# A change to a kernel

A Trainium2 kernel in Tile for eight cores. Each change is traced through the code before it is run; then its result is given, and at the end why.

## The inputs

From the reference program:

~~~python
D_MODEL = 1024
BATCH = 1
SEQ = 2048
DEPTH = 1
D_MIX = 2 * D_MODEL
D_SSD = D_MIX // 2
SSD_HEAD_DIM = 64
SSD_HEADS = D_SSD // SSD_HEAD_DIM
SSD_GROUPS = 2
HEADS_PER_GROUP = SSD_HEADS // SSD_GROUPS
D_STATE = 128
SSD_CONV = 4
CHUNK = 128
D_XBC = D_SSD + 2 * SSD_GROUPS * D_STATE
D_CF = D_MIX - D_SSD
CF_KERNEL = 31
D_FF = 4 * D_MODEL
D_IN_PROJ = D_SSD + D_XBC + SSD_HEADS + 2 * D_CF
EPS = 1e-5
kernel_name = "hymba_style_ssd_conformer_hybrid"
_first_inputs = setup_float32
_narrow_inputs = setup_float32
~~~

The reference program's inputs, by name, type and shape, before any split over the cores:

~~~text
x: bfloat16 [1, 2048, 1024]
c: bfloat16 [1, 1024]
w_ada: bfloat16 [1, 1024, 6144]
b_ada: bfloat16 [1, 6144]
norm_mix_w: bfloat16 [1, 1024]
w_in: bfloat16 [1, 1024, 4624]
conv_ssd_w: bfloat16 [1, 4, 1536]
conv_ssd_b: bfloat16 [1, 1536]
dt_bias: bfloat16 [1, 16]
a_log: bfloat16 [1, 16]
d_skip: bfloat16 [1, 16]
ssd_norm_w: bfloat16 [1, 1024]
conv_cf_w: bfloat16 [1, 31, 1024]
conv_cf_b: bfloat16 [1, 1024]
cf_ln_w: bfloat16 [1, 1024]
cf_ln_b: bfloat16 [1, 1024]
w_out: bfloat16 [1, 2048, 1024]
norm_mlp_w: bfloat16 [1, 1024]
w_mlp1: bfloat16 [1, 1024, 4096]
w_mlp2: bfloat16 [1, 4096, 1024]
norm_final_w: bfloat16 [1024]
~~~

## The kernel

This version passes the check below. Parts that the changes do not touch are left out, as marked.

~~~python
import contextlib
import random
import concourse.bass as bass
import concourse.tile as tile
from concourse import mybir
from concourse.kernels.custom_comms.operand import get_peer_info
from concourse.libnrt import ArmIdentity
F32 = mybir.dt.float32
BF = mybir.dt.bfloat16
AF = mybir.ActivationFunctionType
OP = mybir.AluOpType
AX = mybir.AxisListType
P = 128
D = 1024
KB = 8
T = 256
HALO = 32
TE = T + HALO
SEQ = 2048
DFF = 4096
NH = 16
EPS = 1e-5
GROUPS = [list(range(8))]
C_Z, C_XBC, C_DT, C_A, C_B, C_END = 0, 1024, 2560, 2576, 3600, 4624
def input_shard_spec():
    ax = ("core_a", "core_b", "hbm")
    return {
        "w_ada": (None, ax, None),
        "c": (None, ax),
    }
class Arena:
    def __init__(self, pool, limit):
        self.pool, self.limit, self.specs, self.off = pool, limit, {}, {}
    def want(self, name, shape, dtype, t0, t1, at=None):
        n = 1
        for s in shape[1:]:
            n *= s
        size = (n * mybir.dt.size(dtype) + 31) // 32 * 32
        self.specs[name] = (shape, dtype, t0, t1, size, at)
    def pack(self):
        fixed = [(n, v) for n, v in self.specs.items() if v[5] is not None]
        free = [(n, v) for n, v in self.specs.items() if v[5] is None]
        rng = random.Random(1)
        best = None
        for trial in range(400):
            if trial == 0:
                keys = {n: -v[4] for n, v in free}
            elif trial == 1:
                keys = {n: -v[4] * (v[3] - v[2] + 1) for n, v in free}
            else:
                keys = {n: -v[4] * (v[3] - v[2] + 20) ** rng.choice((0, 0.5, 1)) * rng.uniform(0.4, 1) for n, v in free}
            placed, offs, peak = [], {}, 0
            for name, (_, _, t0, t1, size, at) in fixed + sorted(free, key=lambda kv: keys[kv[0]]):
                off = at
                if off is None:
                    off = 0
                    for o, s, a, b in sorted(placed):
# ... lines 58 to 64 left out
                peak = max(peak, off + size)
            if best is None or peak < best[0]:
                best = (peak, offs)
        assert best[0] <= self.limit, (best[0], self.limit)
        self.off = best[1]
    def __call__(self, name):
        shape, dtype, _, _, _, _ = self.specs[name]
        return self.pool.tile(list(shape), dtype, name=name, tag=name, offset=self.off[name])
def kernel(tc, ins, outs):
    nc = tc.nc
    out = outs[0]
    x, w_in = ins["x"], ins["w_in"]
    V, S, G, PE, SY = nc.vector, nc.scalar, nc.gpsimd, nc.tensor, nc.sync
    with (
        tc.tile_pool(name="big", bufs=1) as big,
        tc.psum_pool(name="pmm", bufs=4) as pmm,
        tc.psum_pool(name="pr", bufs=2) as pr,
        tc.psum_pool(name="pt", bufs=2) as pt,
        tc.tile_pool(name="dram", bufs=1, space=bass.MemoryType.DRAM) as dram,
        contextlib.ExitStack() as stack,
    ):
        stack.enter_context(tc.manual_schedule(engines={mybir.EngineType.SP, mybir.EngineType.Pool, mybir.EngineType.DVE,
                                                       mybir.EngineType.Activation, mybir.EngineType.PE}))
        A = Arena(big, 207 * 1024)
        W = A.want
        W("wxbc", [P, KB, 1552], BF, 0, 39, at=0)
        W("wglu", [P, KB, 2048], BF, 0, 69, at=24832)
        W("wz", [P, KB, 1024], BF, 0, 84, at=24832 + 32768)
        for i in range(8):
            W(f"w1_{i}", [P, KB, 512], BF, 45 if i < 3 else 70 if i < 7 else 85, 139, at=i * 8192)
        W("wo0", [P, 8, 1024], BF, 0, 119, at=74240)
        W("wo1", [P, 8, 1024], BF, 0, 119, at=74240 + 16384)
        for i in range(4):
            W(f"w2_{i}", [P, 4, 1024], BF, 120, 159, at=74240 + i * 8192)
        for i in range(4, 8):
            W(f"w2_{i}", [P, 4, 1024], BF, 105, 159)
        W("identb", [P, P], BF, 0, 200)
        W("identf", [P, P], F32, 0, 200)
        W("onesb", [P, 4], BF, 0, 200)
        W("params", [P, 108], F32, 0, 200)
        W("scw", [P, 48], F32, 0, 13)
        W("hdb", [16, 2], BF, 0, 10)
        W("dskipb", [P, 8], BF, 0, 24)
        W("cin", [P, 1], BF, 0, 5)
        W("warm", [P, 1], F32, 0, 5)
        W("mod", [P, 48], F32, 0, 200)
        W("amix", [P, 8], F32, 0, 200)
        W("amlp", [P, 8], F32, 0, 200)
        W("gmix", [P, D], BF, 70, 130)
        W("gmlp", [P, D], BF, 70, 200)
        W("wf", [P, D], BF, 70, 200)
        W("xt", [P, 2, D], BF, 0, 16)
        W("xr", [P, 2, D], BF, 85, 130)
        W("x2", [P, 2, D], F32, 110, 200)
        W("mhalf", [P, 8], F32, 0, 200)
        W("smallf", [P, 64], F32, 0, 200)
        W("halom", [P, 8], F32, 0, 12)
        W("dskip", [P, 8], F32, 0, 74)
        W("hd", [16, 4], F32, 0, 18)
        W("prow", [56, P], BF, 0, 5)
        W("prowb", [52, P], BF, 0, 24)
        W("prow2", [48, P], BF, 0, 12)
        W("ca", [P, 8], F32, 0, 5)
        W("cab", [P, 2], BF, 0, 30)
        W("wada0", [P, 2048], BF, 0, 8)
        W("wada1", [P, 4096], BF, 0, 24)
        W("mp0", [P, 16], F32, 0, 10)
        W("mp1", [P, 32], F32, 0, 24)
        W("ms0", [16, P], F32, 0, 10)
        W("ms1", [16, 2, P], F32, 0, 24)
        W("mr0", [P, P], F32, 0, 10)
        W("mr1", [P, 2, P], F32, 0, 74)
        W("xh", [HALO, D], BF, 0, 10)
        W("sqj", [P, D], BF, 0, 10)
        W("xs", [P, 2, D], BF, 0, 10)
        W("xsh", [HALO, D], BF, 0, 10)
        W("hT", [P, KB, TE], BF, 10, 84)
        W("dtv", [16, T], F32, 12, 24)
        W("la", [16, T], F32, 12, 24)
        W("acs", [16, T], F32, 12, 24)
        W("wst", [16, T], F32, 12, 24)
        W("onesr", [16, T], F32, 0, 24)
        W("acs3", [80, T], BF, 0, 62)
        W("midb", [16, T], BF, 12, 24)
        W("dgd", [16, 16], F32, 12, 24)
        W("acsr", [16, T], F32, 12, 24)
        W("selc", [80, 16], BF, 0, 62)
        W("tokp", [P, 6, 16], F32, 12, 62)
        W("E", [P, NH, 384], BF, 33, 74)
        for i in range(2):
            W(f"seg{i}", [P, 2, 2, P], F32, 33, 62)
        W("EA", [P, NH, T], BF, 33, 90)
        W("Dt", [P, NH], F32, 12, 30)
        W("dgx", [P, 48, P], BF, 0, 24)
        W("xbT", [P, 12, 260], BF, 15, 24)
        W("xbS", [P, 12, T], BF, 15, 74)
        W("cbm", [P, 2, 384], BF, 25, 74)
        W("trim", [P, P], BF, 0, 30)
        W("btok", [P, 2, 2, P], BF, 25, 30)
        W("xdt", [P, 2, D], BF, 25, 74)
        W("xw", [P, 2, D], BF, 25, 30)
        W("pay", [P, 8, 132], BF, 25, 30)
        W("rcv", [P, 8, 132], BF, 25, 50)
        W("hs", [P, 8, P], F32, 33, 50)
        W("pre", [P, 8, P], BF, 33, 60)
        W("hin", [P, 8, P], BF, 33, 90)
        W("y1", [P, KB, T], BF, 33, 90)
        for i in range(2):
            W(f"th{i}", [P, TE], F32, 33, 69)
        W("uT", [P, KB, TE], BF, 33, 74)
        W("U4", [P, 32, 284], BF, 33, 74)
        W("ccr", [32, D], BF, 0, 18)
        W("sel16", [P, 16], F32, 0, 74)
        W("gmb", [P, 48], BF, 0, 74)
        W("cw", [P, 256], F32, 0, 62)
        W("m32", [P, 32], BF, 0, 62)
        W("cfw", [P, 256, 32], BF, 0, 74)
        W("sz", [P, KB, T], BF, 70, 90)
# ... lines 183 to 206 left out
        W("x2b2", [P, 256], F32, 121, 200)
        for i, n in enumerate((512, 256, 256)):
            W(f"mo1{i}", [P, n], F32, 140, 200)
            W(f"ob1{i}", [P, n], BF, 140, 200)
# ... lines 211 to 214 left out
        def ps(pool, shape, dtype=F32):
            tag = {id(pmm): "mm", id(pr): "r", id(pt): "t"}[id(pool)]
            tp_n[0] += 1
            return pool.tile(list(shape), dtype, tag=tag, name=f"{tag}{tp_n[0]}")
        SYNC = mybir.DependencyInfo(mybir.DependencyClass.Sync, mybir.DependencyReason.DATA)
        bulk_q = []
        def bulk(dst, src):
            ins_ = SY.dma_start(out=dst, in_=src)
            if len(bulk_q) >= 3:
                tc.add_manual_dep(ins_.ins, bulk_q[-3].ins.name, SYNC, reason="paced load")
            bulk_q.append(ins_)
            return ins_
        identf = A("identf")
        G.memset(identf[:], 0.0)
        G.affine_select(out=identf[:], in_=identf[:], compare_op=OP.not_equal, fill=1.0,
                        base=0, pattern=[[-1, P]], channel_multiplier=1)
        identb = A("identb")
        V.tensor_copy(identb[:], identf[:])
        smallf = A("smallf")
        V.memset(smallf[:, 0:4], 1.0)
        halom = A("halom")
        G.memset(halom[:], 1.0)
        G.memset(halom[:, 0:1], 0.0)
        mhalf = A("mhalf")
        G.memset(mhalf[:], -0.5)
        onesb = A("onesb")
        for j, v in enumerate((1.0, 1.0 / 512, 1.0 / D)):
            G.memset(onesb[:, j:j + 1], v)
        onesr = A("onesr")
# ... lines 244 to 251 left out
        sel16 = A("sel16")
        V.tensor_reduce(out=sel16[:], in_=identf[:].rearrange("p (r q) -> p q r", q=16), axis=AX.X, op=OP.add)
        trim = A("trim")
        G.memset(trim[:], 1.0)
        G.affine_select(out=trim[:], in_=trim[:], compare_op=OP.is_ge, fill=0.0,
                        base=0, pattern=[[1, P]], channel_multiplier=-1)
# ... lines 258 to 262 left out
        ca, cin = A("ca"), A("cin")
        SY.dma_start(out=cin[:], in_=ins["c"].rearrange("o k -> k o"), allow_slow_non_contiguous=True)
        pid_s = nc.sync.partition_id()
        pid_v = nc.vector.partition_id()
        wada0, wada1 = A("wada0"), A("wada1")
        S.dma_start(out=wada0[:], in_=ins["w_ada"][0, :, 0:2048])
        prow, prowb, prow2 = A("prow"), A("prowb"), A("prow2")
        r0 = 0
        PO = {}
        prm = []
        for nm, cnt in (("b_ada", 48), ("norm_mix_w", 8), ("norm_mlp_w", 8), ("conv_ssd_b", 12),
                        ("ssd_norm_w", 8), ("conv_cf_b", 8), ("cf_ln_w", 8), ("cf_ln_b", 8)):
            prm.append((nm, r0, cnt))
            PO[nm] = r0
            r0 += cnt
        def load_prm(eng, lst):
            for nm, r, cnt in lst:
                dst = prow[r:r + cnt, :] if r < 56 else prowb[r - 56:r - 56 + cnt, :]
                eng.dma_start(out=dst, in_=ins[nm][0, :].rearrange("(b p) -> b p", p=P))
        warm = A("warm")
        V.memset(warm[:], 0.0)
        S.activation(out=warm[:], in_=warm[:], func=AF.Exp)
        S.activation(out=ca[:, 0:1], in_=cin[:], func=AF.Tanh, scale=0.5)
        xt = A("xt")
        xh = A("xh")
        for t in range(2):
            SY.dma_start(out=xt[:, t, :], in_=x[0, bass.ds(pid_s * T + t * P, P), :])
        SY.dma_start(out=xh[:], in_=x[0, bass.ds((pid_s * T + (SEQ - HALO)) % SEQ, HALO), :])
        ccr = A("ccr")
        V.memset(ccr[0:1, :], 0.0)
        wxbc, wglu, wz = A("wxbc"), A("wglu"), A("wz")
        w3 = w_in[0].rearrange("(kb p) c -> p kb c", p=P)
        SY.dma_start(out=wxbc[:, :, 1536:1552], in_=w3[:, :, C_DT:C_A])
        hd, hdb = A("hd"), A("hdb")
        load_prm(SY, prm[0:2])
        SY.dma_start(out=prow2[:], in_=ins["conv_ssd_w"][0].rearrange("k (b p) -> (k b) p", p=P))
        V.tensor_scalar(out=ca[:, 1:2], in0=ca[:, 0:1], scalar1=0.5, scalar2=0.5, op0=OP.mult, op1=OP.add)
        cab = A("cab")
        V.tensor_tensor(out=cab[:, 0:1], in0=ca[:, 1:2], in1=cin[:], op=OP.mult)
        params = A("params")
        scw = A("scw")
        mod = A("mod")
        def warm_pe(n, cols, pool=pmm):
            pw = ps(pool, [P, 512])
            for _ in range(n):
                PE.matmul(pw[:, 0:cols], lhsT=wada0[:, 0:P], rhs=wada0[:, 0:cols], start=True, stop=True)
        def mod_partial(wt, nblk, mp, ms, between):
            pm = ps(pt, [P, nblk])
            for j in range(nblk):
                PE.matmul(pm[:, j:j + 1], lhsT=wt[:, j * P:(j + 1) * P], rhs=cab[:, 0:1], start=True, stop=True)
            V.tensor_copy(mp[:], pm[:])
            between()
            nh = nblk // 16
            pm2 = ps(pt, [16, nh, P])
            for i in range(nh):
                PE.transpose(pm2[:, i, :], mp[:, i * 16:(i + 1) * 16], identf[:])
            msv = ms[:] if nh == 2 else ms[:].unsqueeze(1)
            return V.tensor_copy(msv, pm2[:])
        @contextlib.contextmanager
        def exchange(dst):
            with tc.collective(replica_groups=GROUPS, shared_outs=[dst], sems=1) as cc:
                def send(src, **kw):
                    inc = cc.remote_dma_broadcast_einops(dst, src, remote_sem=cc.sems[0], **kw)
                    cc.wait_inc(cc.sems[0], inc, acquire=[dst])
                yield send
        def mod_finish(nblk, mr, lo):
            pm3 = ps(pt, [P, nblk])
            for i in range(nblk // 16):
                src = mr[:, i, :] if nblk == 32 else mr[:]
                PE.matmul(pm3[:, i * 16:(i + 1) * 16], lhsT=src, rhs=sel16[:], start=True, stop=True)
            V.tensor_tensor(out=mod[:, lo:lo + nblk], in0=pm3[:], in1=params[:, lo:lo + nblk], op=OP.add)
        mp0, ms0, mr0 = A("mp0"), A("ms0"), A("mr0")
        with exchange(mr0[:]) as send:
            pm = ps(pt, [P, 16])
            for j in range(16):
                PE.matmul(pm[:, j:j + 1], lhsT=wada0[:, j * P:(j + 1) * P], rhs=cab[:, 0:1], start=True, stop=True)
            S.copy(mp0[:], pm[:])
            warm_pe(1, 512)
            pm2 = ps(pt, [16, P])
            PE.transpose(pm2[:], mp0[:], identf[:])
            ms_copy = S.copy(ms0[:], pm2[:])
            warm_pe(1, 512)
            send(ms0[:], repeat="R p f -> S (R p) f")
        first = bulk(wxbc[:, :, 1024:1280], w3[:, :, C_XBC + 1024:C_XBC + 1280])
        tc.add_manual_dep(first.ins, ms_copy.ins.name, SYNC, reason="behind the first exchange")
        bulk(wxbc[:, :, 1280:1536], w3[:, :, C_XBC + 1280:C_XBC + 1536])
        load_prm(SY, prm[3:4])
        for j, nm in enumerate(("dt_bias", "a_log")):
            SY.dma_start(out=hdb[:, j:j + 1], in_=ins[nm][0, :].rearrange("(h o) -> h o", o=1),
                         allow_slow_non_contiguous=True)
        SY.dma_start(out=ccr[1:32, :], in_=ins["conv_cf_w"][0])
        load_prm(SY, prm[2:3] + prm[4:8])
        for q in range(4):
            bulk(wxbc[:, :, q * 256:(q + 1) * 256], w3[:, :, C_XBC + q * 256:C_XBC + (q + 1) * 256])
        for q in range(2):
            bulk(wada1[:, q * 2048:(q + 1) * 2048], ins["w_ada"][0, :, 2048 + q * 2048:4096 + q * 2048])
        dskip, dskipb = A("dskip"), A("dskipb")
        for hh in range(2):
            SY.dma_start(
                out=dskipb[hh * 64:(hh + 1) * 64, :],
                in_=ins["d_skip"][0, :].rearrange("(b h) -> h b", h=2)[hh:hh + 1, :].broadcast_to([64, 8]),
                allow_slow_non_contiguous=True)
        for q in range(4):
            for b, c0 in ((1, C_B), (0, C_A)):
                bulk(wglu[:, :, b * D + q * 256:b * D + (q + 1) * 256], w3[:, :, c0 + q * 256:c0 + (q + 1) * 256])
        for q in range(4):
            bulk(wz[:, :, q * 256:(q + 1) * 256], w3[:, :, q * 256:(q + 1) * 256])
        wo = [A("wo0"), A("wo1")]
        wov = ins["w_out"][0].rearrange("(kb p) c -> p kb c", p=P)
        def load_wo(i):
            for q in range(4):
                bulk(wo[i][:, 2 * q:2 * q + 2, :], wov[:, 8 * i + 2 * q:8 * i + 2 * q + 2, :])
        for q in (1, 0):
            load_wo(q)
        xs, xsh = A("xs"), A("xsh")
        sqj = A("sqj")
        ss = smallf
        def rstd_cols(dst, src, n, p=P):
            V.tensor_scalar(out=dst, in0=src, scalar1=EPS, scalar2=None, op0=OP.add)
            G.tensor_tensor(out=dst, in0=dst, in1=mhalf[0:p, 0:n], op=OP.pow)
        def rstd_sum(dst, a, b):
            V.scalar_tensor_tensor(out=dst, in0=a, scalar=EPS, in1=b, op0=OP.add, op1=OP.add)
            G.tensor_tensor(out=dst, in0=dst, in1=mhalf[:, 0:1], op=OP.pow)
        V.scalar_tensor_tensor(out=sqj[:], in0=xt[:, 0, :], scalar=1.0 / D, in1=xt[:, 0, :], op0=OP.mult, op1=OP.mult,
                               accum_out=ss[:, 0:1])
        S.activation(out=xs[:, 1, :], in_=xt[:, 1, :], func=AF.Square, scale=1.0 / 32, accum_out=ss[:, 1:2])
        rstd_cols(ss[:, 4:5], ss[:, 0:1], 1)
        V.scalar_tensor_tensor(out=sqj[0:HALO, 0:512], in0=xh[:, 0:512], scalar=1.0 / D, in1=xh[:, 0:512],
                               op0=OP.mult, op1=OP.mult, accum_out=ss[0:HALO, 2:3])
        S.activation(out=xsh[:, 512:D], in_=xh[:, 512:D], func=AF.Square, scale=1.0 / 32, accum_out=ss[0:HALO, 3:4])
        G.tensor_scalar(out=ss[:, 5:6], in0=ss[:, 1:2], scalar1=EPS, scalar2=None, op0=OP.add)
        G.tensor_tensor(out=ss[:, 5:6], in0=ss[:, 5:6], in1=mhalf[:, 0:1], op=OP.pow)
        V.tensor_scalar(out=xs[:, 0, :], in0=xt[:, 0, :], scalar1=ss[:, 4:5], scalar2=None, op0=OP.mult)
        V.scalar_tensor_tensor(out=ss[0:HALO, 6:7], in0=ss[0:HALO, 2:3], scalar=EPS, in1=ss[0:HALO, 3:4],
                               op0=OP.add, op1=OP.add)
        G.tensor_tensor(out=ss[0:HALO, 6:7], in0=ss[0:HALO, 6:7], in1=mhalf[0:HALO, 0:1], op=OP.pow)
        V.tensor_scalar(out=xs[:, 1, :], in0=xt[:, 1, :], scalar1=ss[:, 5:6], scalar2=None, op0=OP.mult)
        warm_pe(1, 512)
        pp = ps(pr, [P, 56], BF)
        PE.transpose(pp[:], prow[:], identb[0:56, 0:56])
        V.tensor_copy(params[:, 0:56], pp[:])
        pp2 = ps(pr, [P, 48], BF)
        PE.transpose(pp2[:], prow2[:], identb[0:48, 0:48])
        V.tensor_copy(scw[:], pp2[:])
        dgx = A("dgx")
        def dgx_build(eng, i):
            eng.tensor_tensor(out=dgx[:, 4 * i:4 * i + 4, :], in0=identb[:].unsqueeze(1).broadcast_to([P, 4, P]),
                              in1=scw[:, 4 * i:4 * i + 4].unsqueeze(2).broadcast_to([P, 4, P]), op=OP.mult)
        for i in (2, 5, 8, 11, 0, 3, 6, 9, 1, 4, 7, 10):
            dgx_build(G, i)
        warm_pe(6, 128)
        pxs = [ps(pmm, [P, 2, TE], BF) for _ in range(4)]
        def x_cols(k, t):
            cs = slice(k * P, (k + 1) * P)
            if t < 0:
                PE.transpose(pxs[k // 2][:, k % 2, 0:HALO], xsh[:, cs], identb[0:HALO, 0:HALO])
            else:
                PE.transpose(pxs[k // 2][:, k % 2, HALO + t * P:HALO + (t + 1) * P], xs[:, t, cs], identb[:])
        for k in range(KB):
            x_cols(k, 0)
        V.tensor_scalar(out=xsh[:, 0:512], in0=xh[:, 0:512], scalar1=ss[0:HALO, 6:7], scalar2=None, op0=OP.mult)
        S.activation(out=xsh[:, 512:D], in_=xh[:, 512:D], func=AF.Copy, scale=ss[0:HALO, 6:7])
        for k in range(KB):
            x_cols(k, 1)
        mod_finish(16, mr0, 0)
        for k in range(KB):
            x_cols(k, -1)
        warm_pe(5, 256, pr)
        amix, amlp = A("amix"), A("amlp")
        V.scalar_tensor_tensor(out=amix[:], in0=mod[:, 8:16], scalar=1.0,
                               in1=params[:, PO["norm_mix_w"]:PO["norm_mix_w"] + 8], op0=OP.add, op1=OP.mult)
        hT = A("hT")
        for k in range(KB):
            src = pxs[k // 2][:, k % 2, :]
            if k in (2, 3, 6):
                S.activation(out=hT[:, k, :], in_=src, func=AF.Identity, scale=amix[:, k:k + 1], bias=mod[:, k:k + 1])
            else:
                V.tensor_scalar(out=hT[:, k, :], in0=src, scalar1=amix[:, k:k + 1], scalar2=mod[:, k:k + 1],
                                op0=OP.mult, op1=OP.add)
        V.tensor_scalar(out=hT[:, :, 0:HALO], in0=hT[:, :, 0:HALO], scalar1=halom[:, bass.ds(pid_v, 1)],
                        scalar2=None, op0=OP.mult)
        V.tensor_copy(hd[:, 0:2], hdb[:])
        S.activation(out=hd[:, 2:3], in_=hd[:, 1:2], func=AF.Exp)
        pdt = ps(pt, [16, T])
        for k in range(KB):
            PE.matmul(pdt[:], lhsT=wxbc[:, k, 1536:1552], rhs=hT[:, k, HALO:TE], start=(k == 0), stop=(k == KB - 1))
        dtv, la, acs, wst = (A(n) for n in ("dtv", "la", "acs", "wst"))
        S.activation(out=dtv[:], in_=pdt[:], func=AF.Softplus, bias=hd[:, 0:1])
        V.tensor_scalar(out=la[:], in0=dtv[:], scalar1=hd[:, 2:3], scalar2=-1.0, op0=OP.mult, op1=OP.mult)
        V.tensor_tensor_scan(out=acs[:], data0=onesr[:], data1=la[:], initial=0.0, op0=OP.mult, op1=OP.add)
        acsr, mid = A("acsr"), A("midb")
        Dt, dgd = A("Dt"), A("dgd")
        S.activation(out=wst[:], in_=acs[:], func=AF.Exp, scale=-1.0, bias=acs[:, T - 1:T])
        V.tensor_scalar(out=dgd[:], in0=identf[0:16, 0:16], scalar1=acs[:, T - 1:T], scalar2=None, op0=OP.mult)
        V.tensor_copy(acs3[0:16, :], acs[:])
        V.tensor_tensor(out=acsr[:], in0=acs[:], in1=acs3[0:16, :], op=OP.subtract)
        V.tensor_tensor(out=wst[:], in0=wst[:], in1=dtv[:], op=OP.mult)
        V.tensor_copy(acs3[32:48, :], acsr[:])
        V.tensor_copy(mid[:], acsr[:])
        V.tensor_tensor(out=acs3[64:80, :], in0=acsr[:], in1=mid[:], op=OP.subtract)
        pid_a = nc.scalar.partition_id()
        xbT, xbS = A("xbT"), A("xbS")
        cb0 = PO["conv_ssd_b"]
        tokp = A("tokp")
        def xbc_proj(m):
            pa = ps(pmm, [P, 260])
            for k in range(KB):
                PE.matmul(pa[:], lhsT=wxbc[:, k, m * P:(m + 1) * P], rhs=hT[:, k, 28:TE],
                          start=(k == 0), stop=(k == KB - 1))
            if m % 2:
                S.copy(xbT[:, m, :], pa[:])
            else:
                V.tensor_copy(xbT[:, m, :], pa[:])
        def xbc_conv(m):
            pc = ps(pr, [P, T])
            for k in range(4):
                PE.matmul(pc[:], lhsT=dgx[:, k * 12 + m, :], rhs=xbT[:, m, 1 + k:1 + k + T],
                          start=(k == 0), stop=(k == 3))
            S.activation(out=xbS[:, m, :], in_=pc[:], func=AF.Silu, bias=params[:, cb0 + m:cb0 + m + 1])
        def dt_rows():
            pD = ps(pt, [P, 16])
            PE.matmul(pD[:], lhsT=onesr[:, 0:P], rhs=dgd[:], start=True, stop=True)
            S.activation(out=Dt[:], in_=pD[:], func=AF.Exp)
            ptk = ps(pr, [P, 6, 16])
            for j, src in enumerate((acs, dtv, wst)):
                for t in range(2):
                    PE.transpose(ptk[:, 2 * j + t, :], src[:, t * P:(t + 1) * P], identf[0:16, 0:16])
            V.tensor_scalar(out=tokp[:, 0:2, :], in0=ptk[:, 0:2, :], scalar1=-1.0, scalar2=None, op0=OP.mult)
            V.tensor_copy(tokp[:, 2:6, :], ptk[:, 2:6, :])
        cw = A("cw")
        pcw = ps(pt, [P, 8, 32], BF)
        for b in range(8):
            PE.transpose(pcw[:, b, :], ccr[:, b * P:(b + 1) * P], identb[0:32, 0:32])
        cwq = cw[:].rearrange("p (b q g) -> p b q g", q=4, g=8)
        def cw_copies():
            for s in range(4):
                for q in range(4):
                    V.tensor_copy(cwq[32 * s:32 * s + 32, :, q, :],
                                  pcw[32 * q:32 * q + 32].rearrange("p b (g s) -> p b g s", s=4)[:, :, :, s])
        cfw = A("cfw")
        def cfw_build(lo, hi):
            for h in range(lo, hi):
                G.tensor_tensor(out=cfw[:, h * 16:(h + 1) * 16, :],
                                in0=m32[:].unsqueeze(1).broadcast_to([P, 16, 32]),
                                in1=cw[:, h * 16:(h + 1) * 16].unsqueeze(2).broadcast_to([P, 16, 32]), op=OP.mult)
        xorder = [8, 9, 10, 11] + list(range(8))
        for n_, m in enumerate(xorder):
            xbc_proj(m)
            if n_ == 7:
                cw_copies()
            if n_ == 3:
                dt_rows()
                pp3 = ps(pr, [P, 52], BF)
                PE.transpose(pp3[:], prowb[:], identb[0:52, 0:52])
                V.tensor_copy(params[:, 56:108], pp3[:])
            if n_ >= 4:
                xbc_conv(xorder[n_ - 4])
        mp1, ms1, mr1 = A("mp1"), A("ms1"), A("mr1")
        with exchange(mr1[:]) as send:
            cfw_build(0, 8)
            mod_partial(wada1, 32, mp1, ms1, lambda: xbc_conv(xorder[8]))
            send(ms1[:], repeat="R p h f -> S (R p) h f")
        for m in xorder[9:]:
            xbc_conv(m)
        V.tensor_copy(dskip[:], dskipb[:])
        cbm = A("cbm")
        btok = A("btok")
        pbt = ps(pt, [P, 4, P], BF)
        for g in range(2):
            for t in range(2):
                PE.transpose(pbt[:, 2 * g + t, :], xbS[:, 8 + g, t * P:(t + 1) * P], identb[:])
        V.tensor_copy(btok[:].rearrange("p g t n -> p (g t) n"), pbt[:])
        xdt, xw = A("xdt"), A("xw")
# ... lines 536 to 538 left out
        for t in range(2):
            pxt = ps(pmm, [P, D], BF)
            for b in range(8):
                PE.transpose(pxt[:, b * P:(b + 1) * P], xbS[:, b, t * P:(t + 1) * P], identb[:])
            pxts.append(pxt)
        def xscaled(dst, t, j):
            V.tensor_tensor(out=dst[:, t, :].rearrange("p (h d) -> p h d", d=64),
                            in0=pxts[t][:].rearrange("p (h d) -> p h d", d=64),
                            in1=tokp[:, j + t, :].unsqueeze(2).broadcast_to([P, 16, 64]), op=OP.mult)
        for t in range(2):
            xscaled(xw, t, 4)
        E, EA = A("E"), A("EA")
        segs = [A("seg0"), A("seg1")]
        y1 = A("y1")
        def e_rows(hp):
            pR = ps(pr, [P, 2, T])
            for j in range(2):
                h = 2 * hp + j
                PE.matmul(pR[:, j, :], lhsT=selc[:, h:h + 1].broadcast_to([80, P]), rhs=acs3[:], start=True, stop=True)
            sg = segs[hp % 2]
            for j in range(2):
                h = 2 * hp + j
                for t in range(2):
                    V.tensor_scalar(out=sg[:, j, t, :], in0=pR[:, j, t * P:(t + 1) * P],
                                    scalar1=tokp[:, t, h:h + 1], scalar2=0.0, op0=OP.add, op1=OP.min)
            return pR
        def e_exps(hp, pR):
            S.activation(out=EA[:, 2 * hp:2 * hp + 2, :], in_=pR[:], func=AF.Exp)
            for j in range(2):
                h = 2 * hp + j
                S.activation(out=E[:, h, P:T], in_=pR[:, j, P:T], func=AF.Exp, bias=tokp[:, 0, h:h + 1])
            S.activation(out=E[:, 2 * hp:2 * hp + 2, :].rearrange("p h (b l) -> p h b l", l=P)[:, :, 0:3:2, :],
                         in_=segs[hp % 2][:], func=AF.Exp)
        def y_weights(hp):
            g = hp // 4
            V.tensor_tensor(out=E[:, 2 * hp:2 * hp + 2, :], in0=E[:, 2 * hp:2 * hp + 2, :],
                            in1=cbm[:, g:g + 1, :].broadcast_to([P, 2, 384]), op=OP.mult)
        def y_diag(hp):
            py = ps(pt, [P, T])
            for j in range(2):
                h = 2 * hp + j
                rows = slice(64 * j, 64 * j + 64)
                PE.matmul(py[rows, :], lhsT=xdt[:, 0, h * 64:(h + 1) * 64], rhs=E[:, h, 0:T],
                          start=True, stop=False)
                PE.matmul(py[rows, P:T], lhsT=xdt[:, 1, h * 64:(h + 1) * 64], rhs=E[:, h, T:384],
                          start=False, stop=True)
            V.scalar_tensor_tensor(out=y1[:, hp, :], in0=xbS[:, hp, :], scalar=dskip[:, hp:hp + 1],
                                   in1=py[:], op0=OP.mult, op1=OP.add)
        uT = A("uT")
        ths = [A("th0"), A("th1")]
        U4 = A("U4")
        w1 = {}
        w1v = ins["w_mlp1"][0].rearrange("(kb p) c -> p kb c", p=P)
        ud = [dram.tile([n * P, TE], BF, name=f"ud{b}") for b, n in enumerate((4, 2, 2))]
        def load_w1(idx):
            for i in idx:
                w1[i] = A(f"w1_{i}")
                for h in range(2):
                    bulk(w1[i][:, 4 * h:4 * h + 4, :], w1v[:, 4 * h:4 * h + 4, i * 512:(i + 1) * 512])
        def u4_batch(b, lo, hi):
            SY.dma_start(out=ud[b][:].rearrange("(i p) n -> p i n", p=P), in_=uT[:, lo:hi, :])
            src = ud[b][:].rearrange("(g c) n -> c g n", c=32)
            for s in range(4):
                SY.dma_start(out=U4[32 * s:32 * s + 32, 4 * lo:4 * hi, :], in_=src[:, :, s + 1:s + 285])
        def ssd_scan():
            pre, hs, hin = A("pre"), A("hs"), A("hin")
# ... lines 605 to 607 left out
            for j in range(1, 7):
                for hh in range(2):
                    cs = slice(hh * 64, hh * 64 + 64)
                    V.scalar_tensor_tensor(out=hs[:, j + 1, cs], in0=hs[:, j, cs], scalar=dec[:, j, hh:hh + 1],
                                           in1=rcv[:, j, cs], op0=OP.mult, op1=OP.add)
                G.tensor_copy(pre[:, j, :], hs[:, j, :])
            G.tensor_copy(pre[:, 7, :], hs[:, 7, :])
            with exchange(hin[:]) as send:
                send(pre[:], rearrange="R p S f -> S p R f")
            return hin
        def glu_mm(i):
            pa = ps(pmm, [P, TE])
            pb = ps(pmm, [P, TE])
            for k in range(KB):
                PE.matmul(pb[:], lhsT=wglu[:, k, D + i * P:D + (i + 1) * P], rhs=hT[:, k, :],
                          start=(k == 0), stop=(k == KB - 1))
            for k in range(KB):
                PE.matmul(pa[:], lhsT=wglu[:, k, i * P:(i + 1) * P], rhs=hT[:, k, :],
                          start=(k == 0), stop=(k == KB - 1))
            return pa, pb
        for t in range(2):
            xscaled(xdt, t, 2)
# ... lines 630 to 632 left out
        with exchange(rcv[:]) as send:
            cfw_build(8, 10)
            for g in range(2):
                pS = ps(pr if g else pt, [P, 512])
                for t in range(2):
                    PE.matmul(pS[:], lhsT=btok[:, g, t, :], rhs=xw[:, t, g * 512:(g + 1) * 512],
# ... lines 639 to 642 left out
        for g in range(2):
            pcb = ps(pt, [P, 384])
            Bt, Ct = xbS[:, 8 + g, :], xbS[:, 10 + g, :]
            PE.matmul(pcb[:, 0:T], lhsT=Bt[:, 0:P], rhs=Ct[:], start=True, stop=True)
            PE.matmul(pcb[:, T:384], lhsT=Bt[:, P:T], rhs=Ct[:, P:T], start=True, stop=True)
            V.tensor_tensor(out=cbm[:, g, 0:P], in0=pcb[:, 0:P], in1=trim[:], op=OP.mult)
            V.tensor_copy(cbm[:, g, P:T], pcb[:, P:T])
            V.tensor_tensor(out=cbm[:, g, T:384], in0=pcb[:, T:384], in1=trim[:], op=OP.mult)
        e_exps(0, pR)
        for i in range(8):
            if i:
                pab = glu_mm(i)
            pa, pb = pab
            th = ths[i % 2]
            S.activation(out=th[:], in_=pb[:], func=AF.Tanh, scale=0.5)
            if i < 7:
                pR = e_rows(i + 1)
            V.scalar_tensor_tensor(out=uT[:, i, :], in0=th[:], scalar=1.0, in1=pa[:], op0=OP.add, op1=OP.mult)
            if i < 7:
                e_exps(i + 1, pR)
# ... lines 663 to 672 left out
            if i == 1:
                mod_finish(32, mr1, 16)
                V.scalar_tensor_tensor(out=amlp[:], in0=mod[:, 32:40], scalar=1.0,
                                       in1=params[:, PO["norm_mlp_w"]:PO["norm_mlp_w"] + 8], op0=OP.add, op1=OP.mult)
                V.tensor_copy(gmb[:], mod[:])
            if i >= 2:
                y_diag(i - 2)
        for hp in range(8):
            g = hp // 4
            G.tensor_tensor(out=EA[:, 2 * hp:2 * hp + 2, :], in0=EA[:, 2 * hp:2 * hp + 2, :],
                            in1=xbS[:, 10 + g:11 + g, :].broadcast_to([P, 2, T]), op=OP.mult)
        load_w1(range(3, 7))
        gmix, gmlp, wf = A("gmix"), A("gmlp"), A("wf")
        def gate_row(j):
            dst, col = ((gmix, 16), (gmlp, 40))[j // 2]
            half = j % 2
            pg = ps(pr, [P, 512])
            for b in range(4):
                bb = half * 4 + b
                PE.matmul(pg[:, b * P:(b + 1) * P],
                          lhsT=gmb[:, col + bb:col + bb + 1].broadcast_to([P, P]), rhs=identb[:],
                          start=True, stop=True)
            S.copy(dst[:, half * 512:(half + 1) * 512], pg[:])
        sz, uu = A("sz"), A("uu")
        ccb = PO["conv_cf_b"]
        def z_block(i):
            pz = ps(pmm, [P, T])
            for k in range(KB):
                PE.matmul(pz[:], lhsT=wz[:, k, i * P:(i + 1) * P], rhs=hT[:, k, HALO:TE],
                          start=(k == 0), stop=(k == KB - 1))
            S.activation(out=sz[:, i, :], in_=pz[:], func=AF.Silu)
        def cf_block(i):
            pc = ps(pmm, [P, T])
            for g in range(8):
                for q in range(4):
                    PE.matmul(pc[32 * q:32 * q + 32, :], lhsT=cfw[:, (i * 4 + q) * 8 + g, :],
                              rhs=U4[:, i * 4 + q, 4 * g:4 * g + T], start=(g == 0), stop=(g == 7))
            S.activation(out=uu[:, i, 0, :], in_=pc[:], func=AF.Identity, bias=params[:, ccb + i:ccb + i + 1])
            V.tensor_tensor(out=uu[:, i, 1, :], in0=uu[:, i, 0, :], in1=uu[:, i, 0, :], op=OP.mult)
# ... lines 712 to 714 left out
        def y_off(hp):
            py = ps(pr, [P, T])
            for j in range(2):
                h = 2 * hp + j
                PE.matmul(py[64 * j:64 * j + 64, :], lhsT=hin[:, hp, 64 * j:64 * j + 64], rhs=EA[:, h, :],
                          start=True, stop=True)
            V.tensor_tensor(out=y1[:, hp, :], in0=y1[:, hp, :], in1=py[:], op=OP.add)
            G.tensor_tensor(out=yg[:, hp, :], in0=y1[:, hp, :], in1=sz[:, hp, :], op=OP.mult)
        def y_square(hp):
            V.tensor_tensor(out=ysq[:, hp:hp + 4, :], in0=yg[:, hp:hp + 4, :], in1=yg[:, hp:hp + 4, :], op=OP.mult)
        def y_stats(g):
            pyc = ps(pt, [P, 2])
            for t in range(2):
                for i in range(4):
                    PE.matmul(pyc[:, t:t + 1], lhsT=ysq[:, 4 * g + i, t * P:(t + 1) * P],
                              rhs=onesb[:, 1:2], start=(i == 0), stop=(i == 3))
            c0 = 4 * g
            V.tensor_scalar(out=yc[:, c0:c0 + 2], in0=pyc[:], scalar1=EPS, scalar2=None, op0=OP.add)
            G.tensor_tensor(out=yc[:, c0 + 2:c0 + 4], in0=yc[:, c0:c0 + 2], in1=mhalf[:, 0:2], op=OP.pow)
        def y_out(g):
            c0 = 4 * g
            pyb = ps(pt, [P, T])
            for t in range(2):
                PE.matmul(pyb[:, t * P:(t + 1) * P], lhsT=yc[:, c0 + 2 + t:c0 + 3 + t].broadcast_to([P, P]),
                          rhs=identf[:], start=True, stop=True)
            S.copy(rstdy[:, g, :], pyb[:])
            for i in range(4 * g, 4 * g + 4):
                V.scalar_tensor_tensor(out=yo[:, i, :], in0=yg[:, i, :], scalar=params[:, sn + i:sn + i + 1],
                                       in1=rstdy[:, g, :], op0=OP.mult, op1=OP.mult)
# ... lines 744 to 747 left out
        def u_stats():
            pst = ps(pt, [P, 4])
            for t in range(2):
                for j in range(2):
                    for i in range(8):
                        PE.matmul(pst[:, 2 * j + t:2 * j + t + 1], lhsT=uu[:, i, j, t * P:(t + 1) * P],
                                  rhs=onesb[:, 2:3], start=(i == 0), stop=(i == 7))
            V.tensor_copy(uc[:, 0:4], pst[:])
            V.tensor_tensor(out=uc[:, 4:6], in0=uc[:, 0:2], in1=uc[:, 0:2], op=OP.mult)
            V.tensor_tensor(out=uc[:, 6:8], in0=uc[:, 2:4], in1=uc[:, 4:6], op=OP.subtract)
            V.tensor_scalar(out=uc[:, 6:8], in0=uc[:, 6:8], scalar1=0.0, scalar2=EPS, op0=OP.max, op1=OP.add)
            G.tensor_tensor(out=uc[:, 8:10], in0=uc[:, 6:8], in1=mhalf[:, 0:2], op=OP.pow)
        def u_rows():
            pbc = ps(pt, [P, 2, T])
            for j in range(2):
                for t in range(2):
                    c0 = 8 * j + t
                    PE.matmul(pbc[:, j, t * P:(t + 1) * P], lhsT=uc[:, c0:c0 + 1].broadcast_to([P, P]), rhs=identf[:],
                              start=True, stop=True)
            V.tensor_copy(mean[:], pbc[:, 0, :])
            S.copy(rstdu[:], pbc[:, 1, :])
        def u_out(i):
            V.tensor_tensor(out=ut[:, i:i + 2, :], in0=uu[:, i:i + 2, 0, :],
                            in1=mean[:].unsqueeze(1).broadcast_to([P, 2, T]), op=OP.subtract)
            V.tensor_tensor(out=ut[:, i:i + 2, :], in0=ut[:, i:i + 2, :],
                            in1=rstdu[:].unsqueeze(1).broadcast_to([P, 2, T]), op=OP.mult)
            for j in (i, i + 1):
                S.activation(out=uo[:, j, :], in_=ut[:, j, :], func=AF.Silu, scale=params[:, lw + j:lw + j + 1],
                             bias=params[:, lb + j:lb + j + 1])
# ... lines 777 to 783 left out
        SY.dma_start(out=wf[:], in_=ins["norm_final_w"].rearrange("(o d) -> o d", o=1).broadcast_to([P, D]))
# ... lines 785 to 809 left out
        def wout(t, n, half, lo=0, hi=8):
            src = uo if half else yo
            for kb in range(lo, hi):
                PE.matmul(acc[t, n][:], lhsT=src[:, kb, t * P:(t + 1) * P],
                          rhs=wo[half][:, kb, n * 512:(n + 1) * 512], start=(half == 1 and kb == 0),
                          stop=(half == 0 and kb == 7))
# ... lines 816 to 829 left out
        def load_w2(idx):
            for i in idx:
                w2[i] = A(f"w2_{i}")
                for h in range(2):
                    bulk(w2[i][:, 2 * h:2 * h + 2, :], w2v[:, i * 4 + 2 * h:i * 4 + 2 * h + 2, :])
# ... lines 835 to 837 left out
        FS = 12
        def mlp1(f, ts):
            pf = ps(pmm, [P, ts.stop - ts.start])
            for k in range(KB):
                PE.matmul(pf[:], lhsT=w1[f // 4][:, k, (f % 4) * P:(f % 4 + 1) * P], rhs=h2T[:, k, ts],
                          start=(k == 0), stop=(k == KB - 1))
            S.activation(out=hr[:, f % 4, ts], in_=pf[:], func=AF.Relu)
            V.tensor_tensor(out=hff[:, f, ts], in0=hr[:, f % 4, ts], in1=hr[:, f % 4, ts], op=OP.mult)
        def x2_add(t, n):
            cs = slice(n * 512, (n + 1) * 512)
            V.tensor_tensor(out=x2[:, t, cs], in0=acc[t, n][:], in1=gmix[:, cs], op=OP.mult)
            V.tensor_tensor(out=x2[:, t, cs], in0=x2[:, t, cs], in1=xr[:, t, cs], op=OP.add)
        def x2_sq(t, n):
            cs = slice(n * 512, (n + 1) * 512)
            S.activation(out=sqj2[:, cs], in_=x2[:, t, cs], func=AF.Square, scale=1.0 / 32,
                         accum_out=ss[:, 24 + 2 * t + n:25 + 2 * t + n])
        def x2_norm(t):
            rstd_sum(ss[:, 10 + t:11 + t], ss[:, 24 + 2 * t:25 + 2 * t], ss[:, 25 + 2 * t:26 + 2 * t])
            V.tensor_scalar(out=xs2[:, t, :], in0=x2[:, t, :], scalar1=ss[:, 10 + t:11 + t], scalar2=None, op0=OP.mult)
# ... lines 857 to 918 left out
        cc.wait_entry_barrier(synchronizes=[oall0[:], *(o[:] for o in oal1)])
        def deliver(sem, src, dst, engines, store):
            for arm in tc.SwitchCoreId([mybir.EngineType.Pool, *engines], n=512):
                chip = [ArmIdentity(k, n=512) for k in range(arm - arm % 8, arm - arm % 8 + 8)]
# ... lines 923 to 932 left out
        def mm_half(n):
            a2 = ps(pmm, [P, 512])
            cs = slice(n * 512, (n + 1) * 512)
            for k in range(32):
                PE.matmul(a2[:], lhsT=hff[:, k, 0:P], rhs=w2[k // 4][:, k % 4, cs],
                          start=(k == 0), stop=(k == 31))
            return a2
        def add_half(n, a2):
            cs = slice(n * 512, (n + 1) * 512)
            V.tensor_tensor(out=mo[:, cs], in0=a2[:], in1=gmlp[:, cs], op=OP.mult)
            V.tensor_tensor(out=mo[:, cs], in0=mo[:, cs], in1=x2[:, 0, cs], op=OP.add)
            S.activation(out=sqj2[:, cs], in_=mo[:, cs], func=AF.Square, scale=1.0 / 32, accum_out=ss[:, 16 + n:17 + n])
        def mm_part(u, k0, k1, a3):
            t0, nt, nq = pieces[u]
            nc_ = D // nq
            for k in range(k0, k1):
                for q in range(nq):
                    PE.matmul(a3[nt * q:nt * q + nt, :], lhsT=hff[:, k, P + t0:P + t0 + nt],
                              rhs=w2[k // 4][:, k % 4, nc_ * q:nc_ * q + nc_], start=(k == 0), stop=(k == 31))
        def add_part(u, a3):
            nq = pieces[u][2]
            V.tensor_tensor(out=mo1[u][:], in0=a3[:], in1=gmq[nq][:], op=OP.mult)
            V.tensor_tensor(out=mo1[u][:], in0=mo1[u][:], in1=x2b[u][:], op=OP.add)
            S.activation(out=sqj2[:, 0:D // nq], in_=mo1[u][:], func=AF.Square, scale=1.0 / 32,
                         accum_out=ss[:, 32 + u:33 + u])
        def sum_part(u):
            nq = pieces[u][2]
            pq = ps(pt, [P, 1])
            PE.matmul(pq[:], lhsT=swp[nq][:], rhs=ss[:, 32 + u:33 + u], start=True, stop=True)
            rstd_cols(ss[:, 36 + u:37 + u], pq[:], 1)
            V.scalar_tensor_tensor(out=ob1[u][:], in0=mo1[u][:], scalar=ss[:, 36 + u:37 + u], in1=wfq[nq][:],
                                   op0=OP.mult, op1=OP.mult)
        ov = out[0].rearrange("(r t p) d -> t p r d", t=2, p=P)
        ot = out[0].rearrange("(r t q) d -> t q r d", t=2, q=P)
        def store_p():
            SY.dma_start(out=ov[0, :, 0, :], in_=ob[:])
            for r0, r1 in ((0, 4), (4, 7)):
                SY.dma_start(out=ov[0, :, r0 + 1:r1 + 1, :], in_=oall0[:, r0:r1, :])
        def store_part(u):
            t0, nt, nq = pieces[u]
            nc_ = D // nq
            for own in (True, False):
                for q in range(nq):
                    e = S if u == 2 and q % 2 else SY
                    rs, cs = slice(nt * q, nt * q + nt), slice(nc_ * q, nc_ * q + nc_)
                    if own:
                        e.dma_start(out=ot[1, t0:t0 + nt, 0, cs], in_=ob1[u][rs, :])
                    else:
                        e.dma_start(out=ot[1, t0:t0 + nt, 1:8, cs], in_=oal1[u][rs, :, :])
        SP, ACT = mybir.EngineType.SP, mybir.EngineType.Activation
# ... lines 983 to 987 left out
        V.scalar_tensor_tensor(out=ob[:], in0=mo[:], scalar=ss[:, 22:23], in1=wf[:], op0=OP.mult, op1=OP.mult)
# ... lines 989 to 1001 left out
~~~

## The check

Each version is built for the chip and then run in the instruction-level simulator with its race detector on. The run must end, and the outputs must be finite and agree with the reference within bounds. A version can fail by a data race, a semaphore race, a deadlock, NaN or inf, wrong values, a read of memory that it has not written, or a refusal by the build. The simulator fills memory that was never written with NaN and refuses most reads of bytes that still belong to an earlier tile. Tile gives a tile its slot at its first write; tiles of one tag take their slots in the order in which the code first writes them, while other ready work may be reordered; a deadlock over slots is found when the kernel is built. The race detector takes semaphore waits and drains, with what follows from them, as order. Queue order serves between TensorE's matmuls and transposes, except in the row-tile case below; on another engine it does not order a compute instruction's write after an earlier compute instruction's read, whatever the distance. It also counts as data races, when nothing orders them, two engines on one PSUM bank and 32-partition quadrant, reads included; two matmuls from different row tiles of one tiling mode into one bank and quadrant; and two Pool instructions in which different Q7 cores both read or both write the same 16 partitions, the cores being counted from each operand's start partition. A wait on an engine's compute instruction covers its earlier compute instructions. Most reads of SBUF or PSUM bytes last written under another tensor's name are refused, padding included.

## Change 1, to the kernel above

~~~diff
--- before.py
+++ after.py
@@ -102,13 +102,12 @@
         W("identf", [P, P], F32, 0, 200)
         W("onesb", [P, 4], BF, 0, 200)
         W("params", [P, 108], F32, 0, 200)
-        W("scw", [P, 48], F32, 0, 13)
+        W("scw", [P, 48], F32, 0, 24)
         W("hdb", [16, 2], BF, 0, 10)
         W("dskipb", [P, 8], BF, 0, 24)
         W("cin", [P, 1], BF, 0, 5)
         W("warm", [P, 1], F32, 0, 5)
         W("mod", [P, 48], F32, 0, 200)
-        W("amix", [P, 8], F32, 0, 200)
         W("amlp", [P, 8], F32, 0, 200)
         W("gmix", [P, D], BF, 70, 130)
         W("gmlp", [P, D], BF, 70, 200)
@@ -155,7 +154,11 @@
             W(f"seg{i}", [P, 2, 2, P], F32, 33, 62)
         W("EA", [P, NH, T], BF, 33, 90)
         W("Dt", [P, NH], F32, 12, 30)
-        W("dgx", [P, 48, P], BF, 0, 24)
+        W("dgx", [P, 32, P], BF, 0, 24)
+        for i in range(2):
+            W(f"cva{i}", [P, T], F32, 15, 24)
+        W("hm", [P, 16], F32, 0, 12)
+        W("hhf", [P, 8, HALO], F32, 0, 14)
         W("xbT", [P, 12, 260], BF, 15, 24)
         W("xbS", [P, 12, T], BF, 15, 74)
         W("cbm", [P, 2, 384], BF, 25, 74)
@@ -343,17 +346,18 @@
             ms_copy = S.copy(ms0[:], pm2[:])
             warm_pe(1, 512)
             send(ms0[:], repeat="R p f -> S (R p) f")
+        for j, nm in enumerate(("dt_bias", "a_log")):
+            SY.dma_start(out=hdb[:, j:j + 1], in_=ins[nm][0, :].rearrange("(h o) -> h o", o=1),
+                         allow_slow_non_contiguous=True)
+        load_prm(SY, prm[2:4])
         first = bulk(wxbc[:, :, 1024:1280], w3[:, :, C_XBC + 1024:C_XBC + 1280])
         tc.add_manual_dep(first.ins, ms_copy.ins.name, SYNC, reason="behind the first exchange")
         bulk(wxbc[:, :, 1280:1536], w3[:, :, C_XBC + 1280:C_XBC + 1536])
-        load_prm(SY, prm[3:4])
-        for j, nm in enumerate(("dt_bias", "a_log")):
-            SY.dma_start(out=hdb[:, j:j + 1], in_=ins[nm][0, :].rearrange("(h o) -> h o", o=1),
-                         allow_slow_non_contiguous=True)
-        SY.dma_start(out=ccr[1:32, :], in_=ins["conv_cf_w"][0])
-        load_prm(SY, prm[2:3] + prm[4:8])
+        load_prm(SY, prm[4:8])
         for q in range(4):
             bulk(wxbc[:, :, q * 256:(q + 1) * 256], w3[:, :, C_XBC + q * 256:C_XBC + (q + 1) * 256])
+            if q == 1:
+                SY.dma_start(out=ccr[1:32, :], in_=ins["conv_cf_w"][0])
         for q in range(2):
             bulk(wada1[:, q * 2048:(q + 1) * 2048], ins["w_ada"][0, :, 2048 + q * 2048:4096 + q * 2048])
         dskip, dskipb = A("dskip"), A("dskipb")
@@ -405,19 +409,23 @@
         PE.transpose(pp2[:], prow2[:], identb[0:48, 0:48])
         V.tensor_copy(scw[:], pp2[:])
         dgx = A("dgx")
-        def dgx_build(eng, i):
-            eng.tensor_tensor(out=dgx[:, 4 * i:4 * i + 4, :], in0=identb[:].unsqueeze(1).broadcast_to([P, 4, P]),
-                              in1=scw[:, 4 * i:4 * i + 4].unsqueeze(2).broadcast_to([P, 4, P]), op=OP.mult)
-        for i in (2, 5, 8, 11, 0, 3, 6, 9, 1, 4, 7, 10):
-            dgx_build(G, i)
+        PEM = [8, 9, 10, 11, 0, 2, 4, 6]
+        scm = scw[:].rearrange("p (k m) -> p m k", m=12)
+        for i, m in enumerate(PEM):
+            G.tensor_tensor(out=dgx[:, 4 * i:4 * i + 4, :], in0=identb[:].unsqueeze(1).broadcast_to([P, 4, P]),
+                            in1=scm[:, m, :].unsqueeze(2).broadcast_to([P, 4, P]), op=OP.mult)
         warm_pe(6, 128)
-        pxs = [ps(pmm, [P, 2, TE], BF) for _ in range(4)]
+        KA, KV = (0, 1, 3, 6), (2, 4, 5, 7)
+        pxs = [ps(pmm, [P, 4, T], BF) for _ in range(2)]
+        pxh = ps(pr, [P, KB, HALO], BF)
+        def x_view(k):
+            return pxs[0][:, KA.index(k), :] if k in KA else pxs[1][:, KV.index(k), :]
         def x_cols(k, t):
             cs = slice(k * P, (k + 1) * P)
             if t < 0:
-                PE.transpose(pxs[k // 2][:, k % 2, 0:HALO], xsh[:, cs], identb[0:HALO, 0:HALO])
+                PE.transpose(pxh[:, k, :], xsh[:, cs], identb[0:HALO, 0:HALO])
             else:
-                PE.transpose(pxs[k // 2][:, k % 2, HALO + t * P:HALO + (t + 1) * P], xs[:, t, cs], identb[:])
+                PE.transpose(x_view(k)[:, t * P:(t + 1) * P], xs[:, t, cs], identb[:])
         for k in range(KB):
             x_cols(k, 0)
         V.tensor_scalar(out=xsh[:, 0:512], in0=xh[:, 0:512], scalar1=ss[0:HALO, 6:7], scalar2=None, op0=OP.mult)
@@ -428,24 +436,31 @@
         for k in range(KB):
             x_cols(k, -1)
         warm_pe(5, 256, pr)
-        amix, amlp = A("amix"), A("amlp")
-        V.scalar_tensor_tensor(out=amix[:], in0=mod[:, 8:16], scalar=1.0,
+        amlp, hm, hhf = A("amlp"), A("hm"), A("hhf")
+        V.scalar_tensor_tensor(out=mod[:, 8:16], in0=mod[:, 8:16], scalar=1.0,
                                in1=params[:, PO["norm_mix_w"]:PO["norm_mix_w"] + 8], op0=OP.add, op1=OP.mult)
+        V.tensor_scalar(out=hm[:], in0=mod[:, 0:16], scalar1=halom[:, bass.ds(pid_v, 1)], scalar2=None, op0=OP.mult)
         hT = A("hT")
-        for k in range(KB):
-            src = pxs[k // 2][:, k % 2, :]
-            if k in (2, 3, 6):
-                S.activation(out=hT[:, k, :], in_=src, func=AF.Identity, scale=amix[:, k:k + 1], bias=mod[:, k:k + 1])
-            else:
-                V.tensor_scalar(out=hT[:, k, :], in0=src, scalar1=amix[:, k:k + 1], scalar2=mod[:, k:k + 1],
-                                op0=OP.mult, op1=OP.add)
-        V.tensor_scalar(out=hT[:, :, 0:HALO], in0=hT[:, :, 0:HALO], scalar1=halom[:, bass.ds(pid_v, 1)],
-                        scalar2=None, op0=OP.mult)
+        for j, (op, c0) in enumerate(((OP.mult, 8), (OP.add, 0))):
+            V.tensor_tensor(out=hT[:, :, 0:HALO] if j else hhf[:], in0=hhf[:] if j else pxh[:],
+                            in1=hm[:, c0:c0 + 8].unsqueeze(2).broadcast_to([P, KB, HALO]), op=op)
+        for k in KA:
+            S.activation(out=hT[:, k, HALO:TE], in_=x_view(k), func=AF.Identity, scale=mod[:, 8 + k:9 + k],
+                         bias=mod[:, k:k + 1])
+        for k in KV:
+            V.tensor_scalar(out=hT[:, k, HALO:TE], in0=x_view(k), scalar1=mod[:, 8 + k:9 + k], scalar2=mod[:, k:k + 1],
+                            op0=OP.mult, op1=OP.add)
         V.tensor_copy(hd[:, 0:2], hdb[:])
         S.activation(out=hd[:, 2:3], in_=hd[:, 1:2], func=AF.Exp)
         pdt = ps(pt, [16, T])
+        xorder = [8, 9, 10, 11] + list(range(8))
+        pa2 = [ps(pmm, [P, 260]) for _ in range(2)]
         for k in range(KB):
-            PE.matmul(pdt[:], lhsT=wxbc[:, k, 1536:1552], rhs=hT[:, k, HALO:TE], start=(k == 0), stop=(k == KB - 1))
+            fl = dict(start=(k == 0), stop=(k == KB - 1))
+            PE.matmul(pdt[:], lhsT=wxbc[:, k, 1536:1552], rhs=hT[:, k, HALO:TE], **fl)
+            for j in range(2):
+                m = xorder[j]
+                PE.matmul(pa2[j][:], lhsT=wxbc[:, k, m * P:(m + 1) * P], rhs=hT[:, k, 28:TE], **fl)
         dtv, la, acs, wst = (A(n) for n in ("dtv", "la", "acs", "wst"))
         S.activation(out=dtv[:], in_=pdt[:], func=AF.Softplus, bias=hd[:, 0:1])
         V.tensor_scalar(out=la[:], in0=dtv[:], scalar1=hd[:, 2:3], scalar2=-1.0, op0=OP.mult, op1=OP.mult)
@@ -464,19 +479,30 @@
         xbT, xbS = A("xbT"), A("xbS")
         cb0 = PO["conv_ssd_b"]
         tokp = A("tokp")
-        def xbc_proj(m):
-            pa = ps(pmm, [P, 260])
-            for k in range(KB):
-                PE.matmul(pa[:], lhsT=wxbc[:, k, m * P:(m + 1) * P], rhs=hT[:, k, 28:TE],
-                          start=(k == 0), stop=(k == KB - 1))
-            if m % 2:
+        cva = [A("cva0"), A("cva1")]
+        def xbc_proj(m, pa=None):
+            if pa is None:
+                pa = ps(pmm, [P, 260])
+                for k in range(KB):
+                    PE.matmul(pa[:], lhsT=wxbc[:, k, m * P:(m + 1) * P], rhs=hT[:, k, 28:TE],
+                              start=(k == 0), stop=(k == KB - 1))
+            if m not in PEM:
+                cv = cva[m // 2 % 2]
+                V.tensor_scalar(out=cv[:], in0=pa[:, 1:1 + T], scalar1=scw[:, m:m + 1], scalar2=None, op0=OP.mult)
+                for k in range(1, 4):
+                    V.scalar_tensor_tensor(out=cv[:], in0=pa[:, 1 + k:1 + k + T], scalar=scw[:, k * 12 + m:k * 12 + m + 1],
+                                           in1=cv[:], op0=OP.mult, op1=OP.add)
+                S.activation(out=xbS[:, m, :], in_=cv[:], func=AF.Silu, bias=params[:, cb0 + m:cb0 + m + 1])
+            elif m % 2:
                 S.copy(xbT[:, m, :], pa[:])
             else:
                 V.tensor_copy(xbT[:, m, :], pa[:])
         def xbc_conv(m):
+            if m not in PEM:
+                return
             pc = ps(pr, [P, T])
             for k in range(4):
-                PE.matmul(pc[:], lhsT=dgx[:, k * 12 + m, :], rhs=xbT[:, m, 1 + k:1 + k + T],
+                PE.matmul(pc[:], lhsT=dgx[:, PEM.index(m) * 4 + k, :], rhs=xbT[:, m, 1 + k:1 + k + T],
                           start=(k == 0), stop=(k == 3))
             S.activation(out=xbS[:, m, :], in_=pc[:], func=AF.Silu, bias=params[:, cb0 + m:cb0 + m + 1])
         def dt_rows():
@@ -505,9 +531,8 @@
                 G.tensor_tensor(out=cfw[:, h * 16:(h + 1) * 16, :],
                                 in0=m32[:].unsqueeze(1).broadcast_to([P, 16, 32]),
                                 in1=cw[:, h * 16:(h + 1) * 16].unsqueeze(2).broadcast_to([P, 16, 32]), op=OP.mult)
-        xorder = [8, 9, 10, 11] + list(range(8))
         for n_, m in enumerate(xorder):
-            xbc_proj(m)
+            xbc_proj(m, pa2[n_] if n_ < 2 else None)
             if n_ == 7:
                 cw_copies()
             if n_ == 3:
~~~

### Trace

1. The diff, in order.
 - Arena specs: `scw` lives to 24, `amix` goes, `dgx` shrinks from 48 to 32 blocks, and `cva0/1`, `hm`, `hhf` are new.
 - SP queue: `hdb` and `prm[2:4]` move ahead of `first`; `ccr` moves behind the second quarter of `wxbc`.
 - Conv weights: `PEM` has eight blocks; GpSimd fills `dgx` from the view `scm`.
 - PSUM: `pxs` becomes two pmm tiles `[P,4,T]`, and `pxh` is a new "r" tile.
 - `mod[:, 8:16]` is rewritten in place; `hm` holds the masked scale and bias; `hhf` carries the halo columns.
 - `pa2`: two projection groups run interleaved with `pdt`.
 - `xbc_proj` does the convolution of blocks 1, 3, 5, 7 on VectorE; `xbc_conv` skips them; `xorder` moves up.

2. Space. Per partition, `dgx` drops from 12288 to 8192 bytes. Over 15–24 the additions are 2 × 1024 for `cva` and 192 for `scw`, less 32 for `amix`, so demand falls by 1888. Over 0–12 they are 64 + 1024, so demand falls by 3040. Demand falls in every affected span. The search of `pack` is partly left out, so its exact placement is not derived.

3. Are new lifetimes honest, so that no later tile takes bytes still in use?
 - `hm` (to 12) and `hhf` (to 14) are last read by the halo write into `hT`. Tiles that start later than 14 begin with `xbT`, `xbS` and `cva` at 15, all first written after that.
 - `cva` and `scw` (to 24) are last read at n_=11. `dgx` (to 24) is last read by `xbc_conv(6)` in `for m in xorder[9:]`. The first tiles at 25, such as `btok` and `xw`, are written after that loop.
 - `cva` may sit on tiles that ended by 14. `xh`, `xs`, `xsh`, `prow2`, `halom`, `hdb` and `hhf` all have their last reads before `xbc_proj(1)`.
 The code order agrees with each span.

4. SP queue. Does a moved load block something, or reach a reader late? `prm[2]` fills `prowb[0:8]`, `prm[3]` fills `prowb[8:20]`, and `prm[4:8]` fills 20 to 52. All 52 rows have a writer before the `pp3` transpose. `ccr[1:32]` depends on no PE work directly, and stands in the SP queue behind `first`; `bulk` waits go to earlier loads. `first` still waits on `ms_copy`, whose inputs (`wada0`, `cab`, `identf`) were issued ahead of it. The PE transposes of `ccr` come before the third projection, and `ccr` depends on nothing from that projection. No cycle forms.

5. Conv weights. `scw` column is k·12+m. `scm = ... "p (k m) -> p m k"` gives `scm[:, m, k]`. For i=0, m=8: blocks 0–3 hold columns 8, 20, 32, 44. For i=4, m=0: blocks 16–19 hold 0, 12, 24, 36. For i=7, m=6: blocks 28–31 hold 6, 18, 30, 42. The reader uses `PEM.index(m) * 4 + k`, the same index; the last block is 31 of 32. GpSimd touches only SBUF here, and every operand starts at partition 0, so each core keeps its own partitions. `scw` is written by `V.tensor_copy(scw[:], pp2[:])` first.

6. PSUM sizes and slots. `[P,4,T]` in BF is 4·256·2 = 2048 bytes, exactly one bank. Two `pxs` and two `pa2` tiles make four pmm slots; the earlier pmm tiles are warm-up tiles without readers, so they free themselves. The third projection needs a slot back from `pxs[0]` or `pxs[1]`, which the ScalarE and VectorE `hT` writes release without needing that projection. On "r", the order is `pp`, `pp2`, `pxh`, warm, `ptk`. `pp` is freed by the `params` copy before `pxh`; `ptk` needs a slot that the warm tile gives back after its matmuls, or `pxh` after the `hhf` instruction. On "t", `pm3`, `pdt`, `pcw`, `pD` keep their former order; `pcw` is read at n_=7, while `pD` and its reader use the other slot. No tile waits on its own successor.

7. Bank conflicts. `KA` = 0, 1, 3, 6 go to `pxs[0]`, read only by ScalarE; `KV` = 2, 4, 5, 7 go to `pxs[1]`, read only by VectorE. Their transposes finish before the reads through Tile's tracked dependencies. The halo transposes now write a bank of their own, `pxh`. A transpose clears the `has_written` bits of its bank, but nothing accumulates there. Closed.

8. Interleaved accumulation. At k=0, `pdt`, `pa2[0]` and `pa2[1]` each get `start=True`; at k=7 each gets `stop=True`. Does one start erase another group's bits? The Trainium skill's PSUM page limits the clear to one 2 KiB bank and the quadrants written, and says that two groups open at once in the same bank and quadrant cannot both use `first_mm`. These are three separate PSUM tiles, each padded to a bank, so each clear stays at home.

9. The halo arithmetic. Trip j=0: `hhf = pxh * hm[:, 8:16]`, reading PSUM bf16 once and SBUF once, which is legal for VectorE. Trip j=1: `hT[:, :, 0:HALO] = hhf + hm[:, 0:8]`. `hm` is `mod[:, 0:16]` times the core's mask, so the result is mask·(x·a + b), as before. On core 0 it is 0. `pxh` is wholly written: k=0 to 7, 32 columns each, on 128 partitions. The main columns 32 to 287 come from `x_view(k)`, both token halves written. All of `hT` has a writer.

10. `mod` in place. Columns 8:16 become (mod+1)·w before `hm` and the scales read them; input and output patterns are equal, element by element. Later `mod_finish(32, mr1, 16)` writes only 16:48, and `gmb` is read in `gate_row` from columns 16 and 40 on. `amlp` reads 32:40. Nothing printed reads the raw 8:16 again, and no printed line still names `amix`.

11. VectorE convolution. m=1 arrives at n_=5. `pa` is 260 wide and tap 3 reads 4 to 259. Tap k uses `scw[:, k*12+m]`, so the sum equals the matmul form, kept in fp32. Each instruction has one PSUM input, one SBUF input and a `[P,1]` scalar. Buffers: m=1→0, 3→1, 5→0, 7→1. Could m=5 overwrite `cva0` before Silu of m=1 reads it? Both accesses are on the Tile tile `cva0`, so the write gets a wait on ScalarE. The chained read and write of `cv` are likewise tracked; DVE queue order alone would not suffice, and Tile supplies the wait.

12. Is every `xbS` block written once and on time? `pp3` copies `params[:, 56:108]` at n_=3, so the bias at `cb0`=64 exists by n_=4. Matmul convs run for 8, 9, 10, 11, 0, 2, then 4 in `mod_partial`, then 6; VectorE gives 1, 3, 5, 7. Twelve in all. `xbT` rows 1, 3, 5, 7 stay unwritten, but `xbc_conv` returns before reading them.

13. Order across engines. PE reaches `pa2` after `hT`; VectorE's chain on `pdt` waits on ScalarE's Softplus, which waits on PE only. `pa2` copies follow on both engines, and PE's next slots come from `pxs`. `ptk` at n_=3 needs `acs`, `dtv`, `wst`, all issued earlier. No circle is found.

14. Weighing. No certain fault has appeared. The riskiest new access is the reuse of `cva0` at m=5, closed by Tile's dependency on the Silu that reads `cv[:]`; second is the interleaved accumulation, closed by separate banks. The remaining doubt is the placement search in `pack`, where demand only falls. The forecast is a pass.

Verdict before the run: it passes the check (chance of passing: 86 in 100).

### Result

The version passed the check.

## Why change 1 passed

A near version deadlocked:

~~~text
concourse.bass_interp.DeadlockException: Deadlock detected!
Tile xbS_421 (needed by I-488, InstActivation from kernel.py::507) is waiting for a slot of tag 'xbS' (without tag= or offset=, a tile's tag is its name) of pool 'big' (bufs=1); live tiles on the bytes of that tag's free slots: scw_199.
Tile r28_519 (needed by I-520, InstMatmult from kernel.py::505) is waiting for a slot of tag 'r' of pool 'pr' (bufs=2); all of that tag's slots are held by r24_483, r26_503.
If the tiles on a line above must be live at the same time, raise bufs= for their tag or give some of them another tag.
[cut]
~~~

From that version to this one:

~~~diff
--- before.py
+++ after.py
@@ -103,5 +103,5 @@
         W("onesb", [P, 4], BF, 0, 200)
         W("params", [P, 108], F32, 0, 200)
-        W("scw", [P, 48], F32, 0, 13)
+        W("scw", [P, 48], F32, 0, 24)
         W("hdb", [16, 2], BF, 0, 10)
         W("dskipb", [P, 8], BF, 0, 24)
~~~

The easiest place to break was the lifetime of `scw`. Before the change its last readers built `dgx`, so an end of 13 was enough. Now `xbc_proj` reads `scw[:, m:m + 1]` and the other taps for m = 1, 3, 5, 7, the last at n_ = 11. The line that keeps this right is `W("scw", [P, 48], F32, 0, 24)`: its span overlaps that of `xbS` (15 to 74), so the two get separate bytes.

The near version kept 13 and differs in nothing else. There, by the message, `xbS` waits for bytes on which `scw_199` is still live; the waiter I-488 is an activation, likely the Silu of `xbc_conv` at n_ = 4. Without it the PSUM tiles of the convolutions are not released: `r24_483` and `r26_503` hold both "r" slots, and I-520, a matmul wanting `r28_519`, waits. By the name counter that is likely the convolution at n_ = 6. Behind it on TensorE stand the projections for m = 3, 5, 7, whose results feed the remaining reads of `scw`. So the release of `scw` waits on the writer that waits on it.

The rule comes from the message together with the code: a tile whose bytes belong to another live tile cannot be first written until that tile's last use, here a read, is done.

On a chip. No chip run of this version is shown, and a pass in the simulator leaves that open.

The trace in hindsight. Step 3 decided it: it set the end of `scw` (24) against its last read at n_=11. It did not draw the loop through `xbS` and the "r" slots, and step 14 ranked other accesses as riskiest.

Step 11, "Each instruction has one PSUM input, one SBUF input", is false: the first tap is a `tensor_scalar` with the PSUM input and a scalar only; three taps read `cv` as well. Step 13, Softplus "waits on PE only", is false: its bias `hd[:, 0:1]` is written by `V.tensor_copy(hd[:, 0:2], hdb[:])`.

The byte sums of step 2 recount correctly. Placement rests on the partly left-out `pack`; the result settles the doubt that it finds room, and no slot cycle was found.

To carry over. When a change adds later readers of a buffer placed by hand-declared spans, move its declared end past the last new read, and check which tile first written before that read could otherwise be packed onto its bytes.
